# A change to a kernel

A Trainium2 kernel in raw Bass. Each change is traced through the code before it is run; then its result is given, and at the end why.

## The inputs

From the reference program:

~~~python
D_MODEL = 1024
BATCH = 1
SEQ = 512
DEPTH = 2
CHUNK = 64
D_MIX = D_MODEL
A_WIDTH = D_MIX // 4
A_HEADS = 4
A_HEAD_DIM = A_WIDTH // A_HEADS
A_BLOCK = 128
POOL_WINDOWS = (2, 4, 8, 16)
B_WIDTH = D_MIX // 4
B_GROUP_DIM = B_WIDTH // len(POOL_WINDOWS)
C_WIDTH = D_MIX - A_WIDTH - B_WIDTH
C_HEADS = 8
C_HEAD_DIM = C_WIDTH // C_HEADS
ROPE_BASE = 10000.0
IN_COLS = 2 * A_WIDTH + B_WIDTH + 4 * C_WIDTH
D_FF = ((8 * D_MODEL // 3 + 127) // 128) * 128
CONV_WIDTH = 3
EPS = 1e-6
DEPTH_2 = 1
D_RNN = D_MODEL // 2
RNN_BLOCKS = 8
RNN_BLOCK = D_RNN // RNN_BLOCKS
CONV_WIDTH_2 = 4
LRU_C = 8.0
N_HEADS = 8
HEAD_DIM = 64
N_KV = 2
REP = N_HEADS // N_KV
D_ATT = N_HEADS * HEAD_DIM
CMP_LEN = 32
CMP_STRIDE = 16
CMP_HIDDEN = 256
SLC_BLOCK = 64
SLC_TOPK = 16
WINDOW = 512
Q_BLOCK = 64
D_FF_2 = 4 * D_MODEL
NEG = -1e30
FORCED = 1e4
_drawn_inputs = setup_inputs
def setup_inputs(seed=0):
    out = dict(first_inputs(seed))
    for name, value in second_inputs(seed + 1).items():
        if name != "x":
            out[name + "_2"] = value
    return out
def setup_inputs(seed=0):
    import zlib
    import numpy as np
    out = dict(_drawn_inputs(seed))
    spreads = {}
    factors = {'a_vnorm_g': 5.748, 'lru_ba_2': 56.751, 'lru_bx_2': 25.725, 'cmp_pos_k_2': 8.0}
    for name, (base, spread) in spreads.items():
        noise = np.random.default_rng([zlib.crc32(name.encode()), seed]).standard_normal(out[name].shape)
        drawn = base * np.exp(spread * noise) if base else spread * noise
        out[name] = __import__('jax').numpy.asarray(drawn.astype(out[name].dtype))
    for name, factor in factors.items():
        out[name] = (out[name] * factor).astype(out[name].dtype)
    return out
~~~

## The kernel

This version passes the check below. Parts that the changes do not touch are left out, as marked.

~~~python
import numpy as np
import concourse.bass as bass
from concourse import mybir
from contextlib import ExitStack
F32 = mybir.dt.float32
F32R = mybir.dt.float32r
ALU = mybir.AluOpType
ACT = mybir.ActivationFunctionType
AX = mybir.AxisListType
P = 128
S = 512
D = 1024
KT = D // P
# ... lines 14 to 25 left out
RING = 3
# ... lines 27 to 34 left out
FF0 = WO2 + 4
SLABS = FF0 + 2 * NG2
OWN = WO2
# ... lines 38 to 46 left out
PC_RCONV = PC_POSTMLP + 8
# ... lines 48 to 75 left out
def constants():
# ... lines 77 to 96 left out
    for first in range(2):
        for g, w in enumerate(POOL_WINDOWS):
            lag = tb[None, :] - p[:, None]
            cnt = np.minimum(tb + 1, w) if first == 0 else np.full(BANDW, w)
            band[:, first, g] = np.where((lag >= 0) & (lag < w), 1.0 / cnt[None, :], 0.0) - (lag == 0)
# ... lines 102 to 112 left out
def build(nc, weights, ada, params, xin, wsT, bsb_in, bw_in, cst1, cst2, gatew, w2k, w2v_in, lruw, frow_in, yout):
    ctx = ExitStack()
    with ctx:
        top = [16512]
        def at(name, shape, dt, offset):
            return nc.alloc_sbuf_tensor_at(name, shape, dt, offset=offset)
# ... lines 119 to 124 left out
        def sem(name):
            return ctx.enter_context(nc.semaphore(name))
        x = keep("x", [P, KT, S])
        xh = keep("xh", [P, KT, S], F32R)
        xl = keep("xl", [P, KT, S], F32R)
# ... lines 130 to 135 left out
        mod = keep("mod", [P, 48])
# ... lines 137 to 141 left out
        gains = keep("gains", [P, 4, KT])
# ... lines 143 to 187 left out
        t2 = keep("t2", [P, C2_N])
        def c2(name):
            a, w = C2[name]
            return t2[:, a:a + w]
        dup, alibi, slopes, seen = c2("dup"), c2("alibi"), c2("slopes"), c2("seen")
        alibi_c = c2("alibi_c").rearrange("p (i c) -> p i c", c=32)
        gw = keep("gw", [P, KT, 24])
        gwh = keep("gwh", [P, KT, 24], F32R)
        gwl = keep("gwl", [P, KT, 24], F32R)
        w2kp = keep("w2kp", [P, 2, 2, P])
        w2v = keep("w2v", [P, 2, HD])
        lru = keep("lru", [P, 2, 4, P])
        hid = keep("hid", [P, 2, 2, 2, 32])
        hbias = keep("hbias", [P, 4])
        kcT = keep("kcT", [P, 32])
        vcs = keep("vcs", [32, P])
        hraw = keep("hraw", [P, 2, GRP])
        gate_t = keep("gate_t", [24, S])
        gates = keep("gates", [P, NT, 24])
        soft = keep("soft", [P, 4, 18])
        cst = keep("cst", [P, 4, 2 * NT])
        kcv_at = top[0]
        kcv = keep("kcv", [P, 2, S])
# ... lines 211 to 216 stand in the diff
        cx = keep("cx", [P, 4, S])
        big = max(top[0], kcv_at + 40960)
        rr = at("rr", [P, 4, S], F32, big)
        ii = at("ii", [P, 4, S], F32, big + 8192)
        mm = at("mm", [P, 4, S], F32, big + 16384)
        kkh = at("kkh", [P, 2, KKW], F32R, big + 24576)
        kkl = at("kkl", [P, 2, KKW], F32R, big + 24576 + size([P, 2, KKW]))
        assert big + 24576 + 2 * size([P, 2, KKW]) <= 229368, big
        att = at("att", [P, 4, S], F32, big)
        pb = at("pb", [P, 3, 2, S], F32, big + 8192)
        tsl = at("tsl", [P, 2, 2, S], F32, big + 20480)
        pt = at("pt", [P, 2, 2, NT, P], F32, big + 28672)
        ptc = at("ptc", [32, 2, S], F32, big + 36864)
        frow = at("frow", [P, D], F32, big + 16384)
        g1row = at("g1row", [P, D], F32, kcv_at + 36864)
        g3row = at("g3row", [P, D], F32, big + 40960)
        adab_tail = at("adab_tail", [P, ADA_SLABS - LAYERS * NG, KT, GRP], F32, big)
        assert big + 45056 <= 229368, big
        ymix = at("ymix", [P, KT, S], F32, big)
        yg = at("yg", [P, KT, S], F32, big + 16384)
        x2sq = at("x2sq", [P, 2, 2, S], F32, kcv_at + 8192)
        ff_at = kcv_at + 8192
        ah2 = at("ah2", [P, 3, 2, S], F32R, ff_at)
# ... lines 240 to 244 left out
        ps = ctx.enter_context(nc.psum_tensor("ps", [P, 8, S], F32))
        def bank(b):
            return ps[:, b, :]
        raw_loaded = [sem(f"raw_loaded{s}") for s in range(RING)]
        hi_made = sem("hi_made")
        slab_split = sem("slab_split")
        late_split = sem("late_split")
# ... lines 252 to 267 left out
        nt_ready, nh_ready, nl_ready = sem("nt_ready"), sem("nh_ready"), sem("nl_ready")
# ... lines 269 to 286 left out
        down_done, ffn_added = sem("down_done"), sem("ffn_added")
        ada_loaded, ada_done, ada_evac = sem("ada_loaded"), sem("ada_done"), sem("ada_evac")
        ada_term, ada_summed = sem("ada_term"), sem("ada_summed")
        xf_ready = sem("xf_ready")
        gains_ready = sem("gains_ready")
        zeroed = sem("zeroed")
        gwh_ready, gw_split = sem("gwh_ready"), sem("gw_split")
        proj2_evac = sem("proj2_evac")
        dup_ready, kkh_ready, kk_split = sem("dup_ready"), sem("kkh_ready"), sem("kk_split")
        gates_sig, gates_ready = sem("gates_sig"), sem("gates_ready")
        hbias_ready, hid_ready = sem("hbias_ready"), sem("hid_ready")
        kcv_ready, kcv_evac = sem("kcv_ready"), sem("kcv_evac")
        hraw_ready, hraw_turned = sem("hraw_ready"), sem("hraw_turned")
        gate_sum, gates_turned, gates_kept = sem("gate_sum"), sem("gates_turned"), sem("gates_kept")
        rnn_low = sem("rnn_low")
        cx_init, cx_mid, cx_done = sem("cx_init"), sem("cx_mid"), sem("cx_done")
        lru_ready, sig_ready, th_ready, sqrt_ready = sem("lru_ready"), sem("sig_ready"), sem("th_ready"), sem("sqrt_ready")
        ix_ready = sem("ix_ready")
        decay_ready, aa_ready, uu_ready, scan_ready, rnn_ready = (sem("decay_ready"), sem("aa_ready"), sem("uu_ready"),
                                                              sem("scan_ready"), sem("rnn_ready"))
        staged2, s2_done, sc_done, exp_done, rs_ready, p_ready = (sem("staged2"), sem("s2_done"), sem("sc_done"),
                                                                 sem("exp_done"), sem("rs_ready"), sem("p_ready"))
        cmp_step = sem("cmp_step")
# ... lines 310 to 316 stand in the diff
        x2sq_ready, x2sd_ready, r2_ready, r2_diag = sem("x2sq_ready"), sem("x2sd_ready"), sem("r2_ready"), sem("r2_diag")
        rl_ready, ab_ready, ah2_ready, act2_split = sem("rl_ready"), sem("ab_ready"), sem("ah2_ready"), sem("act2_split")
        down2_done, y2_added = sem("down2_done"), sem("y2_added")
        stored = sem("stored")
        block = ctx.enter_context(nc.Block())
        tensor_counts = (ada_done,)
        scalar_counts = (rl_ready, ah2_ready)
        vector_counts = (ada_evac, ada_summed, up_scaled, conv_done, ffn_added, a_ready, act_split, y2_added, act2_split, ab_ready)
        def past(eng, s, n):
            eng.wait_ge(s, n + 1)
        def col(i, n=1):
            return prm[:, i:i + n] if isinstance(i, int) else prm[:, bass.ds(i, n)]
        def cols(t, i, n):
            return t[:, i:i + n] if isinstance(i, int) else t[:, bass.ds(i, n)]
        ws_f = ws[:, :, :].rearrange("p a b -> p (a b)")
        mix_bank = (0, 4, 2, 6)
        s_units = ((0,), (1, 3), (2,))
        s_banks = ((0, 1), (4, 5), (6, 7), (4, 5))
        s_cols = (0, 0, 0, 384)
        soffs = (0, 512, 1024, 896)
        mean_bank = (3, 3, 3, 2)
        halves = (slice(0, HD), slice(HD, P))
        UNITS = 4 * 9
# ... lines 340 to 346 left out
        def _(sp):
# ... lines 348 to 350 left out
            def cols_dram(n):
                return weights[n, :, :] if isinstance(n, int) else weights[bass.ds(n, 1), :, :].rearrange("a p c -> p (a c)")
# ... lines 353 to 356 left out
                sp.dma_start(x[:, 2 * i:2 * i + 2, :], xin[:, 2 * i:2 * i + 2, :]).then_inc(x_loaded[i], 16)
            sp.dma_start(raw[:, 0, half:SLABW], weights[0, :, half:SLABW]).then_inc(raw_loaded[0], 16)
            sp.dma_start(x[:, 4:KT, :], xin[:, 4:KT, :]).then_inc(x_loaded[2], 16)
            load(1, 1)
            load(2, 2)
            sp.dma_start(ws[:, :, :], wsT).then_inc(ws_loaded, 16)
            with sp.Fori(1, SLABS // RING) as i:
                for s in range(RING):
                    load(i * RING + s, s)
            for n in range(SLABS // RING * RING, SLABS):
                load(n, n % RING)
            for o in range(KT):
                b = half_of(o)
                sp.wait_ge(x2_ready, KT + o + 1)
                sp.dma_start(yout[:, b, :], x[:, b, :]).then_inc(stored, 16)
            sp.wait_ge(stored, 16 * KT)
        @block.gpsimd
        def _(pool):
            def low(n, s):
                pool.wait_ge(hi_made, n + 1)
                pool.tensor_tensor(wl[:, s, :], raw[:, s, :], wh[:, s, :].bitcast(F32), ALU.subtract).then_inc(late_split, 1)
            for n in range(OWN, OWN + 3):
                low(n, n % RING)
# ... lines 380 to 390 stand in the diff
                    low(i * RING + s, s)
            for n in range(SLABS // RING * RING, SLABS):
                low(n, n % RING)
        @block.tensor
        def _(pe):
            pe.sem_inc(slab_used, RING)
            for s in tensor_counts:
                pe.sem_inc(s, 1)
            def product(out, w_hi, w_lo, m_hi, m_lo, start, stop):
                pe.matmul(out, w_hi, m_hi, start=start, stop=False)
                pe.matmul(out, w_hi, m_lo, start=False, stop=False)
                return pe.matmul(out, w_lo, m_hi, start=False, stop=stop)
# ... lines 403 to 409 stand in the diff
                    pe.wait_ge(*(ready or split(n)))
                order = [(m, i) for m in ms for i in range(len(kts))]
                if fresh is not None or free is not None:
                    order.sort(key=lambda o: o[1])
                for m, i in order:
                    if first and m == 0 and i == 0:
                        pe.wait_ge(first_split, 1)
                    if first and m == 0 and i == KT // 2:
                        pe.wait_ge(*split(n))
                    if fresh is not None and m == 0:
                        pe.wait_ge(fresh[0], fresh[1] + i + 1)
                    kt = kts[i]
                    w = slice(kt * GRP + m * P, kt * GRP + m * P + P)
                    last = product(bank(b0 + m), wh[:, s, w], wl[:, s, w], xh[:, kt, :], xl[:, kt, :],
                                   start and i == 0, stop and i == len(kts) - 1)
                    if half is not None and m == 0 and i == len(kts) - 1:
                        last.then_inc(half, 1)
                    elif free is not None and m == 1 and i < len(kts) - 1:
                        last.then_inc(free, 1)
                if stop and ms[-1] == 1:
                    last.then_inc(slab_used, 1)
            def slab_tm(n, s, b0):
                pe.wait_ge(*split(n))
                for i in range(NT):
                    out = ps[:, b0 + i // 2, (i % 2) * GRP:(i % 2 + 1) * GRP]
                    tok = slice(i * P, (i + 1) * P)
                    for kt in range(KT):
                        w = slice(kt * GRP, (kt + 1) * GRP)
                        last = product(out, xh[:, kt, tok], xl[:, kt, tok], wh[:, s, w], wl[:, s, w], kt == 0, kt == KT - 1)
# ... lines 439 to 464 left out
            for l in range(LAYERS):
# ... lines 466 to 471 left out
                for c in range(W_IN):
                    if c >= 3:
                        evacuated(c - 3)
                    if c in fm_slabs:
                        slab_fm(n0 + c, c % RING, 2 * (c % 3), fresh=(nl_ready, l * 2 * KT) if c == 0 else None,
                                first=c == 0 and l == 0)
# ... lines 478 to 585 left out
                def up(j, n, s, fresh=None):
                    past(pe, up_scaled, l * 4 * NG + j * 4 - 2 if fresh is None else l * 4 * NG)
                    slab_fm(n, s, 0, fresh, ready=(slab_split, n + 1))
# ... lines 589 to 591 left out
                    slab_fm(n + 1, (s + 1) % RING, 2, ready=(slab_split, n + 2))
                def down(j, par, n, s):
                    past(pe, act_split, l * 2 * NG + j * 2 + 2)
                    pe.wait_ge(slab_split, n + 1)
# ... lines 596 to 604 left out
                up(0, n0 + MLP0, MLP0 % RING, fresh=(nl_ready, l * 2 * KT + KT))
# ... lines 606 to 615 left out
            def turn_x(half, t, b):
                for i in range(4):
                    last = pe.transpose(ps[:, b, i * P:(i + 1) * P], x[:, 4 * half + i, tokens(t)], ident)
                last.then_inc(xt_done, 1)
# ... lines 620 to 631 left out
            def project(c, ms=(0, 1)):
# ... lines 633 to 639 left out
                else:
                    slab_fm(n, n % RING, 2 * (c % 2), fresh=(nl_ready, 4 * KT) if c == 0 else None, ms=ms)
# ... lines 642 to 704 left out
            for kt in range(KT):
                last = product(ps[0:24, 4, :], gwh[:, kt, :], gwl[:, kt, :], xh[:, kt, :], xl[:, kt, :], kt == 0, kt == KT - 1)
# ... lines 707 to 784 left out
            def out_tokens(n, f, i, kts, start, stop):
                s = n % RING
                for c, kt in enumerate(kts):
                    w = slice((kt % 4) * S, (kt % 4 + 1) * S)
                    last = product(bank(NT * f + i), xh[:, kt, tokens(i)], xl[:, kt, tokens(i)], wh[:, s, w], wl[:, s, w],
# ... lines 790 to 825 left out
                pe.wait_ge(r2_diag, t + 1)
                turned_over((0, 1, 2, 3, 4, 5), (t,))
            turned_over((6, 7), (0, 1))
            pe.wait_ge(r2_diag, 3)
            turned_over(range(KT), (2,))
            pe.wait_ge(r2_diag, 4)
            for kt in range(KT):
                turn_x2(kt, 3).then_inc(xt_done, 1)
            def up2(g, n, s, fresh=None):
                past(pe, rl_ready, g * 2)
                slab_fm(n, s, 0, fresh)
            def down2_part(o, par, s, start, stop):
                i, f = divmod(o, 2)
                for kt in range(2):
                    w = slice(kt * D + f * S, kt * D + f * S + S)
                    last = product(bank(2 + o % 4), ah2[:, par, kt, tokens(i)], al2[:, par, kt, tokens(i)], wh[:, s, w], wl[:, s, w],
                                   start and kt == 0, stop and kt == 1)
                return last
            def down2(g, par, n, s):
                past(pe, act2_split, g * 2 + 2)
                pe.wait_ge(*split(n))
                past(pe, y2_added, g * 8)
                for o in range(KT):
# ... lines 849 to 855 stand in the diff
                    up2(it * 3 + (1 + v), n, (FF0 + 1 + 2 * v) % RING)
                    down2(it * 3 + v, v, n + 1, (FF0 + 2 + 2 * v) % RING)
            for g in range(NG2 - 3, NG2):
                n = FF0 - 1 + 2 * g
                up2(g, n, n % RING)
                if g < NG2 - 1:
                    down2(g - 1, (g - 1) % 3, n + 1, (n + 1) % RING)
            last_two = ((NG2 - 2, SLABS - 2), (NG2 - 1, SLABS - 1))
            def last_part(o, which):
                g, n = last_two[which]
                return down2_part(o, g % 3, n % RING, which == 0, which == 1)
            past(pe, act2_split, 2 * NG2 - 2)
            pe.wait_ge(*split(SLABS - 2))
            past(pe, y2_added, KT * (NG2 - 2))
            for o in range(4):
                last_part(o, 0)
            past(pe, act2_split, 2 * NG2)
            pe.wait_ge(*split(SLABS - 1))
            for o in range(4):
                last_part(o, 1).then_inc(down2_done, 1)
            for o in range(4, KT):
                past(pe, y2_added, KT * (NG2 - 2) + o - 3)
                last_part(o, 0)
                last_part(o, 1).then_inc(down2_done, 1)
        @block.scalar
        def _(act):
# ... lines 882 to 885 left out
            def high(n, s, third):
                act.wait_ge(raw_loaded[s], third * 16 + 16)
                act.activation(wh[:, s, :], raw[:, s, :], ACT.Copy).then_inc(hi_made, 1)
# ... lines 889 to 892 left out
            def square(nk, i, buf, src, th, gain=1.0):
                if i >= 2:
                    act.wait_ge(sq_added, th * (KT - 2) + max(1, i - 2))
                act.activation(buf[:, i % 2, :], src[:, i, :], ACT.Square, scale=gain).then_inc(sq_ready, 1)
            def root(th):
                act.wait_ge(sum_done, th + 1)
                act.activation(std[:, :], bank(7), ACT.Sqrt, bias=eps[:, :], scale=1.0 / D).then_inc(std_ready, 1)
            def root_tokens(th):
                act.wait_ge(sum_done, th + 1)
                act.activation(inv_tok[:, 0, :], ps[:, 7, 0:NT], ACT.Sqrt, bias=eps[:, :], scale=1.0 / D).then_inc(std_ready, 1)
            def flatten(n):
                act.dma_start(rows[n, :].rearrange("(k p) -> p k", p=P), gains[:, n, :], allow_slow_non_contiguous=True).then_inc(row_moved, 16)
# ... lines 905 to 907 left out
            def highs(sk, buf, shift):
                for i in range(KT):
                    act.wait_ge(nt_ready, (sk - 2 * LAYERS) * KT + i + 1)
                    act.activation(xh[:, i, :], buf[:, i % 2, :], ACT.Identity, bias=mod[:, shift + i:shift + i + 1])\
                       .then_inc(nh_ready, 1)
            def high_x(i, gain):
                act.activation(xh[:, i, :], x[:, i, :], ACT.Copy, scale=gain).then_inc(nh_ready, 1)
            half = SLABW // 2
            act.wait_ge(first_loaded, 16)
            act.activation(wh[:, 0, 0:half], raw[:, 0, 0:half], ACT.Copy).then_inc(first_hi, 1)
            act.wait_ge(params_loaded, 16)
            for i in range(KT):
                if i in (0, 2, 4):
                    act.wait_ge(x_loaded[i // 2], 16)
                if i == 4:
                    act.wait_ge(raw_loaded[0], 16)
                    act.activation(wh[:, 0, half:SLABW], raw[:, 0, half:SLABW], ACT.Copy).then_inc(hi_made, 1)
# ... lines 925 to 930 left out
            for l in range(LAYERS):
# ... lines 932 to 947 left out
                act.activation(rtok[:, :], ps[:, 7, 0:NT], ACT.Copy).then_inc(rt_ready, 1)
                act.wait_ge(rt_ready, l + 1)
                def evacuate_tokens(c):
                    used(n0 + c)
                    for i in range(NT):
                        src = ps[:, 2 * (c % 3) + i // 2, (i % 2) * GRP:(i % 2 + 1) * GRP]
                        dst = va[:, i, :] if c == 1 else xb[:, i, :] if c == 2 else vr[:, i, (c - 7) * GRP:(c - 6) * GRP]
                        last = act.activation(dst, src, ACT.Gelu_apprx_tanh if c == 1 else ACT.Copy, scale=rtok[:, i:i + 1])
# ... lines 956 to 962 left out
                act.activation(vss[:, 1, :], vss[:, 0, :], ACT.Sqrt, bias=eps[:, :], scale=1.0 / GRP).then_inc(vstd_ready, 1)
                for c in range(2, W_IN):
# ... lines 965 to 974 left out
                    if c == 3 and l == 0:
                        act.activation(silu_c[:, :], col(PC_C, KT), ACT.Silu).then_inc(silu_c_ready, 1)
                        act.wait_ge(lru_step, 1)
                        act.activation(lru_c[:, 1, :], lru_c[:, 0, :], ACT.Exp, scale=-1.0).then_inc(lru_exp, 1)
# ... lines 979 to 985 left out
                    if c == 8:
                        for pair in range(2):
                            act.wait_ge(pool_ready, l * 2 + pair + 1)
                            act.activation(pooled[:, pair, :], bank(6 + pair), ACT.Copy).then_inc(pooled_ready, 1)
                for j in range(2):
                    act.wait_ge(ya_ready, l * 2 + j + 1)
                    act.activation(xh[:, j, :], ya[:, j, :], ACT.Copy).then_inc(mix_hi, 1)
                for j in range(2):
                    act.wait_ge(yb_ready, l * 2 + j + 1)
                    act.activation(xh[:, 2 + j, :], bank(2 + j), ACT.Copy, scale=col(l * PC_LN + (PC_L + 10 + j))).then_inc(mix_hi, 1)
                def keep_values(p):
                    act.wait_ge(pv_done, l * 4 + p + 1)
                    act.activation(y[:, p, :], bank(2), ACT.Copy).then_inc(y_evac, 1)
# ... lines 999 to 1005 left out
                def deviation(p):
                    act.wait_ge(var_ready, l * 4 + p + 1)
                    act.activation(k[:, p, :], bank(6 + p % 2), ACT.Sqrt, bias=eps[:, :]).then_inc(gsd_ready, 1)
                def high_gated(p):
                    act.wait_ge(gm_ready, l * 4 + p + 1)
                    act.activation(xh[:, 4 + p, :], y[:, p, :], ACT.Copy).then_inc(mix_hi, 1)
# ... lines 1012 to 1027 left out
                def ada_load(a):
                    past(act, ada_summed, a)
                    act.dma_start(adab[:, :, :].rearrange("p k c -> p (k c)"),
                                  ada[a, :, :] if isinstance(a, int) else ada[bass.ds(a, 1), :, :].rearrange("a p c -> p (a c)")).then_inc(ada_loaded, 16)
# ... lines 1032 to 1054 left out
                def conv_tap(r, j):
                    c = l * PC_CONVN + j * 16 + (PC_CONV + r * 4)
                    past(act, up_scaled, l * 4 * NG + j * 4 + r + 1)
                    act.activation(cv[:, r, :], upb[:, r, :], ACT.Identity, bias=col(c + 3), scale=col(c + 2)).then_inc(cv_init, 1)
                def mlp_step(j, base, thirds, c, par):
# ... lines 1060 to 1070 left out
                    for r in range(2):
                        past(act, a_ready, l * 2 * NG + j * 2 + r + 1)
                        act.activation(ah[:, par, r, :], ab[:, r, :], ACT.Copy).then_inc(ah_ready, 1)
# ... lines 1074 to 1100 left out
            act.activation(inv_tok[:, 3, :], inv_tok[:, 2, :], ACT.Sqrt, bias=eps[:, :], scale=1.0 / D).then_inc(std_ready, 1)
            act.wait_ge(gains_ready, 2)
            flatten(1)
            highs(4, nt2, shift=0)
            act.wait_ge(tables_loaded, 16 * 9)
            act.activation(gwh[:, :, :], gw[:, :, :], ACT.Copy).then_inc(gwh_ready, 1)
# ... lines 1107 to 1110 left out
            def keep_projection(c):
                used(PROJ[c])
                b0 = 2 * (c % 2)
                for m in range(2):
                    if c == 0:
                        last = act.activation(kcv[:, m, :], bank(b0 + m), ACT.Copy)
                    elif c == 1:
                        last = act.activation(ksw[:, m, :], bank(b0 + m), ACT.Copy)
                    elif c == 2:
                        last = act.activation(vv[:, 2 * m:2 * m + 2, :], ps[:, b0 + m, :].rearrange("p (i d) -> p i d", i=2), ACT.Copy)
                    elif c in (3, 4):
                        i = 2 * (c - 3) + m
                        act.activation(cx[:, i, :], bank(b0 + m), ACT.Identity, bias=col(PC_RCONV + 5 * i + 4),
                                       scale=col(PC_RCONV + 5 * i + 3)).then_inc(cx_init, 1)
                    elif c in (5, 6):
                        last = act.activation(gg[:, 2 * (c - 5) + m, :], bank(b0 + m), ACT.Gelu_apprx_tanh)
                    else:
                        last = act.activation(q2[:, 2 * (c - 7) + m, :], bank(b0 + m), ACT.Copy, scale=-HD ** -0.5)
                if c not in (3, 4):
                    last.then_inc(proj2_evac, 1)
            def recurrent_sigmoids(which, tiles):
                for i in tiles:
                    n = 4 * which + i
                    act.wait_ge(lru_ready, n + 1)
                    act.activation((rr, ii)[which][:, i, :], bank(4 + n % 2), ACT.Sigmoid, bias=col((PC_BA, PC_BX)[which] + i))\
                       .then_inc(sig_ready, 1)
            def keep_hidden(kv):
                used(CMP[2 * kv + 1])
                act.activation(hraw[0:2 * CMPC, kv, :], ps[0:2 * CMPC, 6, 0:GRP], ACT.Copy).then_inc(hraw_ready, 1)
            def hidden(kv):
                act.wait_ge(hraw_turned, kv + 1)
                for m in range(2):
                    act.activation(hbias[:, 2 * kv + m:2 * kv + m + 1], ps[:, 7, m * P + POS_COL:m * P + POS_COL + 1], ACT.Copy)\
                       .then_inc(hbias_ready, 1)
                act.wait_ge(hbias_ready, 2 * kv + 2)
                for m in range(2):
                    for g in range(2):
                        act.activation(hid[:, kv, m, g, 0:N_CMP], ps[:, 7, m * P + g * CMPC:m * P + g * CMPC + N_CMP],
                                       ACT.Gelu_apprx_tanh, bias=hbias[:, 2 * kv + m:2 * kv + m + 1]).then_inc(hid_ready, 1)
# ... lines 1150 to 1156 left out
            for kv in range(2):
                for g in range(2):
                    act.wait_ge(dup_ready, 2 * kv + g + 1)
                    act.activation(kkh[0:HD, kv, KKG * g:KKG * g + S], ps[0:HD, 4 + 2 * kv + g, :], ACT.Copy)
                    act.activation(kkh[HD:P, kv, KKG * g:KKG * g + S - 1], ps[HD:P, 4 + 2 * kv + g, 1:S], ACT.Copy)
                    act.activation(kkh[:, kv, KKG * g + S:KKG * g + S + 31:2], col(PC_POS + 16 * kv, 16), ACT.Copy).then_inc(kkh_ready, 1)
# ... lines 1163 to 1176 left out
            for i in range(4):
                act.activation(mm[:, i, :], rr[:, i, :], ACT.Tanh, scale=lru_c[:, 5, i:i + 1]).then_inc(th_ready, 1)
            after(CMP[1])
            act.wait_ge(th_ready, 4)
            for i in range(4):
                act.activation(rr[:, i, :], rr[:, i, :], ACT.Exp, scale=lru_c[:, 4, i:i + 1]).then_inc(decay_ready, 1)
            for i in range(4):
                act.activation(mm[:, i, :], mm[:, i, :], ACT.Sqrt, scale=-1.0).then_inc(sqrt_ready, 1)
# ... lines 1185 to 1202 left out
            act.activation(std[:, :], bank(6), ACT.Sqrt, bias=eps[:, :], scale=2.0 / D).then_inc(std4_ready, 1)
            hidden(1)
            over_partitions(g3row, 3)
            def stage(r):
                for g in range(2):
                    act.activation(tsl[:, r % 2, g, :], alibi, ACT.Copy, scale=slopes[:, r + 4 * g:r + 4 * g + 1]).then_inc(staged2, 1)
            def exps(U):
                v = U % 9
                if v < 8:
                    w = (v % 4 + 1) * P
                    for g in range(2):
                        act.wait_ge(sc_done, unit_signals(U) - (1 - g))
                        at = 2 * v + g
                        act.activation(pb[:, U % 3, g, 0:w], pb[:, U % 3, g, 0:w], ACT.Exp, bias=soft[:, 0, at:at + 1], scale=-1.0,
                                       accum_out=soft[:, 1, at:at + 1]).then_inc(exp_done, 1)
                else:
                    act.wait_ge(sc_done, unit_signals(U))
                    act.activation(pb[:, U % 3, :, 0:P], pb[:, U % 3, :, 0:P], ACT.Exp, scale=-1.0).then_inc(exp_done, 1)
            def keep_turned(U):
# ... lines 1222 to 1225 left out
                if v < 8:
                    w = (v % 4 + 1) * P
                    act.activation(pt[:, U % 2, :, 0:v % 4 + 1, :], ps[:, 4:6, 0:w].rearrange("p g (j t) -> p g j t", t=P), ACT.Copy)                       .then_inc(pt_evac, 1)
                else:
                    act.activation(ptc[0:N_CMP, :, :], ps[0:N_CMP, 4:6, :], ACT.Copy).then_inc(pt_evac, 1)
            def heads_out(r):
                act.wait_ge(values_used, 9 * r + 9)
                act.activation(att[:, r, :], bank(6 + r % 2), ACT.Copy).then_inc(att_evac, 1)
# ... lines 1234 to 1238 left out
            act.activation(kcT[:, 0:N_CMP], ps[:, 7, 0:N_CMP], ACT.Copy).then_inc(kcv_evac, 1)
            act.activation(vcs[0:N_CMP, :], ps[0:N_CMP, 7, P:2 * P], ACT.Copy).then_inc(kcv_evac, 1)
            for U in range(UNITS):
# ... lines 1242 to 1247 left out
                if U in (5, 6, 7, 10):
                    i = (5, 6, 7, 10).index(U)
                    act.wait_ge(nt4_ready, i + 1)
                    act.activation(xh[:, i, :], gg[:, i, :], ACT.Copy).then_inc(nh4_ready, 1)
# ... lines 1252 to 1263 left out
            act.activation(std[:, :], bank(7), ACT.Sqrt, bias=eps[:, :], scale=2.0 / D).then_inc(std4_ready, 1)
            for i in range(4):
                act.wait_ge(nt4_ready, 4 + i + 1)
                act.activation(xh[:, 4 + i, :], nt2[:, i % 2, :], ACT.Copy).then_inc(nh4_ready, 1)
# ... lines 1268 to 1270 left out
                act.activation(sqb2[:, t % 2, :], bank(NT * f + t), ACT.Square, accum_out=tn[:, f, t:t + 1]).then_inc(ysq_ready, 1)
            def y_deviation(t):
                if t < 3:
                    act.wait_ge(yw_done, t + 1)
                else:
                    used(WO2 + 3)
                y_square(1, t)
                act.wait_ge(ysq_ready, 4 + t + 1)
                act.wait_ge(y_part, 1)
                act.activation(tn[:, 2, t:t + 1], tn[:, 1, t:t + 1], ACT.Sqrt, bias=tn[:, 0, 4 + t:5 + t], scale=1.0 / D).then_inc(ysd_ready, 1)
            def x2_deviation(t):
                act.wait_ge(x2_ready, 2 * t + 2)
                act.activation(x2sq[:, t % 2, :, :], x[:, t:t + NT + 1:NT, :], ACT.Square, accum_out=tn[:, 3, t:t + 1]).then_inc(x2sq_ready, 1)
                act.wait_ge(x2sq_ready, t + 1)
                act.activation(tn[:, 3, 4 + t:5 + t], tn[:, 3, t:t + 1], ACT.Sqrt, bias=eps[:, :], scale=1.0 / D).then_inc(x2sd_ready, 1)
            for n in (WO2, WO2 + 1):
                used(n)
                after(n)
            used(WO2 + 2)
            for t in range(NT):
                y_square(0, t)
            y_deviation(0)
            for t in range(1, NT):
                y_deviation(t)
# ... lines 1295 to 1303 stand in the diff
                past(act, ab_ready, g * 2)
                past(act, ah2_ready, g * 2)
                for r in range(2):
                    act.activation(rl[:, r, :], bank(r), ACT.Relu).then_inc(rl_ready, 1)
                for r in range(2):
                    past(act, rl_ready, g * 2 + r + 1)
                    act.activation(ah2[:, par, r, :], rl[:, r, :], ACT.Square).then_inc(ah2_ready, 1)
                if n_s is not None:
                    high(n + RING, n_s, thirds)
            relu_step(0, FF0, (FF0 + RING) // RING, FF0 % RING, 0)
            with act.Fori(0, (NG2 - 1) // 3 - 1) as it:
                for v in range(3):
                    c = FF0 + 1 + 2 * v
                    n = it * 6 + c
                    relu_step(it * 3 + (1 + v), n, it * 2 + (c + RING) // RING, c % RING, (1 + v) % 3)
                    used(n + 1)
                    high(n + 1 + RING, (c + 1) % RING, it * 2 + (c + 1 + RING) // RING)
            for g in range(NG2 - 3, NG2):
                n = FF0 - 1 + 2 * g
                relu_step(g, n, (n + RING) // RING, n % RING if n + RING < SLABS else None, g % 3)
                if g < NG2 - 1:
                    used(n + 1)
                    after(n + 1)
            for t in range(NT):
# ... lines 1328 to 1333 left out
                act.activation(tn[:, 2, 4 + t:5 + t], tn[:, 1, 4 + t:5 + t], ACT.Sqrt, bias=tn[:, 0, 4 + t:5 + t], scale=1.0 / D).then_inc(ysd_ready, 1)
        @block.vector
        def _(dve):
# ... lines 1337 to 1376 left out
            def low_x(sk, gain, tiles=tuple(range(KT))):
                for i in tiles:
                    dve.wait_ge(nh_ready, sk * KT + i + 1)
                    dve.scalar_tensor_tensor(xl[:, i, :], x[:, i, :], gain(i), xh[:, i, :].bitcast(F32), ALU.mult, ALU.subtract)\
                       .then_inc(nl_ready, 1)
            def normalise(sk, buf, gain, shift, by):
                def low(i):
                    dve.wait_ge(nh_ready, sk * KT + i + 1)
                    dve.scalar_tensor_tensor(xl[:, i, :], buf[:, i % 2, :], mod[:, shift + i:shift + i + 1],
                                             xh[:, i, :].bitcast(F32), ALU.add, ALU.subtract).then_inc(nl_ready, 1)
                for i in range(KT):
                    if i >= 2:
                        dve.wait_ge(nl_ready, sk * KT + i - 1)
                    dve.scalar_tensor_tensor(buf[:, i % 2, :], x[:, i, :], gain(i), by, ALU.mult, ALU.mult).then_inc(nt_ready, 1)
                    if i >= 1:
                        low(i - 1)
                low(KT - 1)
# ... lines 1394 to 1404 left out
            def ada_out(a):
                past(dve, ada_done, a + 1)
                dve.tensor_tensor(cols(mod, a * 2, 2), ps[:, 7, 0:2], col(a * 2 + PC_ADAB, 2), ALU.add).then_inc(ada_evac, 1)
            def low_slab(n, s):
                dve.wait_ge(hi_made, n + 1)
                dve.tensor_tensor(wl[:, s, :], raw[:, s, :], wh[:, s, :].bitcast(F32), ALU.subtract).then_inc(slab_split, 1)
            half = SLABW // 2
            dve.wait_ge(first_hi, 1)
            dve.tensor_tensor(wl[:, 0, 0:half], raw[:, 0, 0:half], wh[:, 0, 0:half].bitcast(F32), ALU.subtract).then_inc(first_split, 1)
            low_x(0, lambda i: col(PC_L + i), range(4))
            dve.wait_ge(hi_made, 1)
            dve.tensor_tensor(wl[:, 0, half:SLABW], raw[:, 0, half:SLABW], wh[:, 0, half:SLABW].bitcast(F32), ALU.subtract)\
               .then_inc(slab_split, 1)
            low_x(0, lambda i: col(PC_L + i), range(4, KT))
            low_slab(1, 1)
            for i in range(1, KT - 1):
                add_square(0, 0, i, sqb)
            low_slab(2, 2)
            dve.wait_ge(ws_loaded, 16)
            dve.memset(ws[HD:P, :, 0:HD], 0.0).then_inc(constants_set, 1)
            for l in range(LAYERS):
                n0 = l * LAYER_SLABS
                def ahead(c):
                    low_slab(n0 + c + RING, (c + RING) % RING)
# ... lines 1429 to 1491 left out
                def centre(p):
                    dve.wait_ge(mean_ready, l * 4 + p + 1)
                    dve.tensor_tensor(y[:, p, :], y[:, p, :], bank(mean_bank[p]), ALU.subtract).then_inc(yc_ready, 1)
# ... lines 1495 to 1505 left out
                def low_gated(p):
                    dve.wait_ge(mix_hi, l * 8 + p + 5)
                    dve.tensor_tensor(xl[:, 4 + p, :], y[:, p, :], xh[:, 4 + p, :].bitcast(F32), ALU.subtract).then_inc(mix_split, 1)
                decayed(0)
                for j in range(2):
                    dve.wait_ge(mix_hi, l * 8 + j + 3)
                    dve.scalar_tensor_tensor(xl[:, 2 + j, :], bank(2 + j), col(l * PC_LN + (PC_L + 10 + j)),
                                             xh[:, 2 + j, :].bitcast(F32), ALU.mult, ALU.subtract).then_inc(mix_split, 1)
                decayed(1)
                for j in range(2):
                    dve.wait_ge(mix_hi, l * 8 + j + 1)
                    dve.tensor_tensor(xl[:, j, :], ya[:, j, :], xh[:, j, :].bitcast(F32), ALU.subtract).then_inc(mix_split, 1)
# ... lines 1518 to 1545 left out
                def turned_low(tiles):
                    low_x(l * 2 + 1, lambda i: col(l * PC_LN + (PC_L + 16 + i)), tiles)
# ... lines 1548 to 1559 left out
                turned_low(range(6))
                add_mixed(6)
                add_mixed(7)
                turned_low((6, 7))
# ... lines 1564 to 1590 left out
                def gate_low(j, par, r):
                    dve.wait_ge(ah_ready, l * 2 * NG + j * 2 + r + 1)
                    dve.tensor_tensor(al[:, par, r, :], ab[:, r, :], ah[:, par, r, :].bitcast(F32), ALU.subtract).then_inc(act_split, 1)
# ... lines 1594 to 1613 left out
                with dve.Fori(0, (NG - 1) // 2) as it:
                    for v in range(2):
# ... lines 1616 to 1626 left out
                        low_slab(n + 1, MLP0 % RING)
                        ada_sum(l * NG + j, adab, l * NG + j + 1)
                        low_slab(n + 2, (MLP0 + 1) % RING)
# ... lines 1630 to 1633 left out
                        low_slab(n + 3, (MLP0 + 2) % RING)
# ... lines 1635 to 1638 left out
                def next_norm(o):
# ... lines 1640 to 1643 left out
                    if o == 5:
                        low_slab(n0 + LAYER_SLABS + 1, (LAYER_SLABS + 1) % RING)
                low_slab(n0 + LAYER_SLABS, LAYER_SLABS % RING)
                add_down(NG - 1, n0 + (LAYER_SLABS - 1), next_norm)
                if l == 0:
                    for i in range(1, KT - 1):
                        add_square(l * 2 + 2, l * 2 + 2, i, sqb)
                    low_slab(n0 + LAYER_SLABS + 2, (LAYER_SLABS + 2) % RING)
            past(dve, ada_evac, LAYERS * NG)
            def fold(n, scale, g):
                dve.scalar_tensor_tensor(gains[:, n, :], mod[:, scale:scale + KT], 1.0, col(g, KT), ALU.add, ALU.mult).then_inc(gains_ready, 1)
            for n, (scale, g) in enumerate(((8, PC_PREMIX), (16, PC_POSTMIX), (32, PC_PREMLP))):
                fold(n, scale, g)
            dve.wait_ge(gains_ready, 1)
            dve.tensor_tensor(gains[:, 0, :], gains[:, 0, :], col(PC_FINAL, KT), ALU.mult).then_inc(gains_ready, 1)
# ... lines 1659 to 1675 left out
            normalise(4, nt2, lambda i: gains[:, 0, i:i + 1], shift=0, by=bank(6))
            def token_major(half, b0):
                dve.wait_ge(xt_done, 4 * half + 4)
# ... lines 1679 to 1684 left out
            dve.tensor_tensor(gwl[:, :, :], gw[:, :, :], gwh[:, :, :].bitcast(F32), ALU.subtract).then_inc(gw_split, 1)
            def low2(i):
                low_slab(B2 + i, (B2 + i) % RING)
# ... lines 1688 to 1696 left out
            for kv in range(2):
                for g in range(2):
                    dve.wait_ge(kkh_ready, 2 * kv + g + 1)
                    b = 4 + 2 * kv + g
                    dve.tensor_tensor(kkl[0:HD, kv, KKG * g:KKG * g + S], ps[0:HD, b, :], kkh[0:HD, kv, KKG * g:KKG * g + S].bitcast(F32), ALU.subtract)
                    dve.tensor_tensor(kkl[HD:P, kv, KKG * g:KKG * g + S - 1], ps[HD:P, b, 1:S], kkh[HD:P, kv, KKG * g:KKG * g + S - 1].bitcast(F32), ALU.subtract)
                    dve.tensor_tensor(kkl[:, kv, KKG * g + S:KKG * g + S + 31:2], col(PC_POS + 16 * kv, 16), kkh[:, kv, KKG * g + S:KKG * g + S + 31:2].bitcast(F32),
                                      ALU.subtract).then_inc(kk_split, 1)
# ... lines 1705 to 1759 left out
            def attention_norm():
# ... lines 1761 to 1763 left out
                def low4(i):
                    dve.wait_ge(nh4_ready, 4 + i + 1)
                    dve.tensor_tensor(xl[:, 4 + i, :], nt2[:, i % 2, :], xh[:, 4 + i, :].bitcast(F32), ALU.subtract).then_inc(nl4_ready, 1)
                for i in range(4):
                    if i >= 2:
                        dve.wait_ge(nl4_ready, i - 1)
                    dve.scalar_tensor_tensor(nt2[:, i % 2, :], att[:, i, :], col(PC_NATT + i), rstd[:, :], ALU.mult, ALU.mult)\
# ... lines 1771 to 1774 left out
            def minima(U):
# ... lines 1776 to 1781 left out
                if v < 8:
                    w = (v % 4 + 1) * P
                    for g in range(2):
                        at = 2 * v + g
                        dve.memset(soft[:, 3, at:at + 1], 0.0)
                        dve.tensor_tensor_reduce(out=pb[:, U % 3, g, 0:w], in0=ps[:, 2 * (U % 2) + g, 0:w], in1=tsl[:, r % 2, g, S - w:S],
                                                 scale=1.0, scalar=3e38, op0=ALU.add, op1=ALU.min,
                                                 accum_out=soft[:, 0, at:at + 1]).then_inc(sc_done, 1)
                else:
# ... lines 1791 to 1800 left out
                    dve.tensor_tensor(blocks(U), blocks(U), over_blocks(cst[:, 0, :]), ALU.subtract).then_inc(sc_done, 1)
# ... lines 1802 to 1838 left out
                dve.wait_ge(ysd_ready, t + 1)
                dve.reciprocal(tn[:, 2, 4 + t:5 + t], tn[:, 2, t:t + 1]).then_inc(yi_ready, 1)
                dve.wait_ge(yi_ready, t + 1)
                dve.wait_ge(yg_ready, 4 + t + 1)
                for f in range(2):
                    b = NT * f + t
                    dve.scalar_tensor_tensor(x[:, b, :], yg[:, b, :], tn[:, 2, 4 + t:5 + t], x[:, b, :], ALU.mult, ALU.add).then_inc(x2_ready, 1)
            def second_scale(t):
                dve.wait_ge(x2sd_ready, t + 1)
                dve.reciprocal(tn[:, 1, 4 + t:5 + t], tn[:, 3, 4 + t:5 + t]).then_inc(r2_ready, 1)
                dve.wait_ge(r2_ready, t + 1)
                dve.tensor_scalar(rstd[:, tokens(t)], ident, tn[:, 1, 4 + t:5 + t], None, ALU.mult).then_inc(r2_diag, 1)
            dve.wait_ge(row_moved, 32)
            dve.wait_ge(xf_ready, 8)
            for t in range(NT):
                y_gained(0, t)
            dve.tensor_scalar(tn[:, 0, 4:8], tn[:, 0, 0:4], 1.0 / D, EPS, ALU.mult, ALU.add).then_inc(y_part, 1)
            y_gained(1, 0)
            residual(0)
            for t in range(1, NT):
                y_gained(1, t)
                residual(t)
                second_scale(t - 1)
# ... lines 1862 to 1876 stand in the diff
                past(dve, rl_ready, g * 2 + r + 1)
                dve.tensor_tensor(ab2[:, r, :], rl[:, r, :], rl[:, r, :], ALU.mult).then_inc(ab_ready, 1)
            def relu_low(g, par, r):
                past(dve, ab_ready, g * 2 + r + 1)
                past(dve, ah2_ready, g * 2 + r + 1)
                dve.tensor_tensor(al2[:, par, r, :], ab2[:, r, :], ah2[:, par, r, :].bitcast(F32), ALU.subtract).then_inc(act2_split, 1)
            def add_down2(g, n, between):
                for o in range(KT):
                    if o < KT - 1:
                        dve.wait_ge(down2_done, g * (KT - 1) + o + 1)
                    else:
                        dve.wait_ge(slab_used, n + 1 + RING)
                    dve.tensor_tensor(ymix[:, o, :], ymix[:, o, :], bank(2 + o % 4), ALU.add).then_inc(y2_added, 1)
                    between(o)
            for r in range(2):
                relu_square(0, r)
            for r in range(2):
                relu_low(0, 0, r)
            with dve.Fori(0, NG2 // 3 - 1) as it:
                for v in range(3):
                    def activation(o):
                        if o in (1, 2):
                            relu_square(it * 3 + (1 + v), o - 1)
                        if o in (3, 4):
                            relu_low(it * 3 + (1 + v), (1 + v) % 3, o - 3)
                    add_down2(it * 3 + v, it * 6 + (FF0 + 2 + 2 * v), activation)
            for g in range(NG2 - 3, NG2 - 1):
                def activation(o):
                    if o in (1, 2):
                        relu_square(g, o - 1)
                    if o in (3, 4):
                        relu_low(g, g % 3, o - 3)
                add_down2(g - 1, FF0 + 2 * g, activation)
# ... lines 1910 to 2051 left out
~~~

## The check

Each version is built for the chip and then run in the instruction-level simulator with its race detector on. The run must end, and the outputs must be finite and agree with the reference within bounds. A version can fail by a data race, a semaphore race, a deadlock, NaN or inf, wrong values, a read of memory that it has not written, or a refusal by the build. The simulator fills memory that was never written with NaN and refuses most reads of bytes that still belong to an earlier tile.

## Change 1, to the kernel above

~~~diff
--- before.py
+++ after.py
@@ -211,6 +211,7 @@
         vv = keep("vv", [P, NT, GRP])
         sqb2 = at("sqb2", [P, 2, S], F32, kcv_at)
         nt2 = at("nt2", [P, 2, S], F32, kcv_at + 4096)
+        nt4 = at("nt4", [P, 4, S], F32, kcv_at)
         ksw = keep("ksw", [P, 2, S])
         q2 = keep("q2", [P, 4, S])
         gg = keep("gg", [P, 4, S])
@@ -310,7 +311,7 @@
         t_done, pt_evac, values_used, att_evac = sem("t_done"), sem("pt_evac"), sem("values_used"), sem("att_evac")
         sq4_ready, sq4_used, std4_ready, rstd4_ready = sem("sq4_ready"), sem("sq4_used"), sem("std4_ready"), sem("rstd4_ready")
         nt4_ready, nh4_ready, nl4_ready = sem("nt4_ready"), sem("nh4_ready"), sem("nl4_ready")
-        xt_done = sem("xt_done")
+        xt_done, nt_odd = sem("xt_done"), sem("nt_odd")
         row_moved = sem("row_moved")
         yw_done, yg_ready, ysq_ready, y_part = sem("yw_done"), sem("yg_ready"), sem("ysq_ready"), sem("y_part")
         ysd_ready, yi_ready, x2_ready = sem("ysd_ready"), sem("yi_ready"), sem("x2_ready")
@@ -380,11 +381,12 @@
             for i in range(4):
                 pool.wait_ge(nh4_ready, i + 1)
                 pool.tensor_tensor(xl[:, i, :], gg[:, i, :], xh[:, i, :].bitcast(F32), ALU.subtract).then_inc(rnn_low, 1)
-            first = -(-(OWN + 3) // RING)
             low(OWN + 3, (OWN + 3) % RING)
             pool.wait_ge(nt4_ready, 8)
             pool.memset(ymix[:, :, :], 0.0).then_inc(zeroed, 1)
-            for n in range(OWN + 4, first * RING):
+            low(FF0, FF0 % RING)
+            first = -(-(FF0 + 2) // RING)
+            for n in range(FF0 + 2, first * RING):
                 low(n, n % RING)
             with pool.Fori(first, SLABS // RING) as i:
                 for s in range(RING):
@@ -403,7 +405,9 @@
             def split(n):
                 if isinstance(n, int) and n < OWN:
                     return slab_split, n + 1
-                return late_split, n + (1 - OWN)
+                if isinstance(n, int) and n <= FF0:
+                    return late_split, n + (1 - OWN)
+                return late_split, n - OWN
             def slab_fm(n, s, b0, fresh=None, half=None, kts=tuple(range(KT)), start=True, stop=True, first=False, free=None, ready=None,
                         ms=(0, 1)):
                 if not first:
@@ -849,7 +853,9 @@
                     if o >= 4:
                         past(pe, y2_added, g * 8 + o - 3)
                     down2_part(o, par, s, True, True).then_inc(down2_done if o < KT - 1 else slab_used, 1)
+            pe.wait_ge(nt_odd, 1)
             up2(0, FF0, FF0 % RING, fresh=(nl_ready, 5 * KT))
+            pe.wait_ge(slab_split, OWN + 1)
             with pe.Fori(0, NG2 // 3 - 1) as it:
                 for v in range(3):
                     n = it * 6 + (FF0 + 1 + 2 * v)
@@ -1295,9 +1301,15 @@
                 x2_deviation(t - 1)
             x2_deviation(3)
             after(WO2 + 2)
-            for i in range(KT):
-                act.wait_ge(nt_ready, KT + i + 1)
-                act.activation(xh[:, i, :], nt2[:, i % 2, :], ACT.Copy).then_inc(nh_ready, 1)
+            for i in range(1, KT, 2):
+                act.wait_ge(xt_done, KT + i + 1)
+                if i >= 4:
+                    act.wait_ge(nl_ready, 5 * KT + i - 3)
+                act.activation(nt4[:, i % 4, :], bank(i), ACT.Identity, bias=mod[:, 24 + i:25 + i], scale=gains[:, 2, i:i + 1]).then_inc(nt_odd, 1)
+                act.wait_ge(nt_ready, KT + i // 2 + 1)
+                act.activation(xh[:, i - 1, :], nt4[:, (i - 1) % 4, :], ACT.Copy).then_inc(nh_ready, 1)
+                act.wait_ge(nt_odd, i // 2 + 1)
+                act.activation(xh[:, i, :], nt4[:, i % 4, :], ACT.Copy).then_inc(nh_ready, 1)
             after(FF0 - 1)
             def relu_step(g, n, thirds, n_s, par):
                 used(n)
@@ -1862,15 +1874,20 @@
             second_scale(3)
             def turned_low(i):
                 dve.wait_ge(nh_ready, 5 * KT + i + 1)
-                dve.tensor_tensor(xl[:, i, :], nt2[:, i % 2, :], xh[:, i, :].bitcast(F32), ALU.subtract).then_inc(nl_ready, 1)
-            for i in range(KT):
+                dve.tensor_tensor(xl[:, i, :], nt4[:, i % 4, :], xh[:, i, :].bitcast(F32), ALU.subtract).then_inc(nl_ready, 1)
+            def scaled(i):
                 dve.wait_ge(xt_done, KT + i + 1)
-                if i >= 2:
-                    dve.wait_ge(nl_ready, 5 * KT + i - 1)
-                dve.tensor_scalar(nt2[:, i % 2, :], bank(i), gains[:, 2, i:i + 1], mod[:, 24 + i:25 + i], ALU.mult, ALU.add).then_inc(nt_ready, 1)
-                if i >= 1:
-                    turned_low(i - 1)
-            turned_low(KT - 1)
+                if i >= 4:
+                    dve.wait_ge(nl_ready, 5 * KT + i - 3)
+                dve.tensor_scalar(nt4[:, i % 4, :], bank(i), gains[:, 2, i:i + 1], mod[:, 24 + i:25 + i], ALU.mult, ALU.add).then_inc(nt_ready, 1)
+            scaled(0)
+            for i in range(0, KT, 2):
+                if i + 2 < KT:
+                    scaled(i + 2)
+                turned_low(i)
+                turned_low(i + 1)
+                if i == 2:
+                    low_slab(FF0 + 1, (FF0 + 1) % RING)
             dve.wait_ge(zeroed, 2)
             def relu_square(g, r):
                 past(dve, act2_split, g * 2)
~~~

### Trace

1. The diff, hunk by hunk.
 - `nt4`, [P,4,S] F32, is added at `kcv_at` (8192 bytes), over `sqb2` and `nt2`.
 - A new semaphore `nt_odd`.
 - Pool: `low(FF0)` comes after the memset, FF0+1 is skipped, and `first` is recomputed from FF0+2.
 - PE `split(n)`: `late_split` counts drop by one for n > FF0 and for loop values.
 - PE: a wait on `nt_odd` before `up2(0)`, and on `slab_split` OWN+1 after it.
 - ACT: odd tiles are scaled out of `bank(i)` into `nt4`, then the highs are made in pairs.
 - DVE: even tiles are scaled by `scaled`, lows read `nt4`, and `low_slab(FF0+1)` is placed at i == 2.

2. Bytes of `nt4`. `kcv` is 2·512·4 = 4096 bytes and `vv` is 4·256·4 = 4096 (GRP is 256, as `(i % 2) * GRP` in a 512-wide bank implies). So `nt4` ends at `kcv_at + 8192`, where `x2sq` and `ah2` begin. Slots 0 and 1 are `sqb2`; slots 2 and 3 are `nt2`. No allocation grows.

3. Does an old access still touch slots 0 and 1? `y_square` on ACT writes `sqb2[:, t % 2, :]`. ACT waits `ysq_ready, 4 + t + 1`, with 8 at t = 3, before giving `ysd_ready`. DVE waits `ysd_ready, t + 1` in the residual, with 4 at t = 3, and only then reaches `scaled(0)`. ACT's own write of slot 1 follows that same `ysq_ready` 8 wait. Ordered on both engines.

4. Slots 2 and 3: the last printed users of `nt2` are the attention norm's highs on ACT (`nh4_ready`) and `low4` on DVE (`nl4_ready`). DVE's lows waited for `nh4_ready`, which covers ACT's highs, and DVE's later waits on its own `yi_ready` cover the lows themselves, so slot 2 is free for DVE. ACT writes slot 3 after `used(WO2 + 3)`, and the output product on PE consumes the `xl` tiles those lows produced. PE's wait on `nl4_ready` is in left-out lines, but that consumption is unchanged.

5. Reuse inside the eight tiles. ACT i = 5 overwrites slot 1 after `nl_ready` 5·KT+2, which is `turned_low(1)`; that waited for `nh_ready` 5·KT+2, ACT's own read. i = 7 waits 5·KT+4, tile 3. DVE `scaled(4)` waits 5·KT+1, tile 0; `scaled(6)` waits 5·KT+3, tile 2. Each slot's two readers, the high and the low, precede the overwrite.

6. Can the pair of engines lock?
 - DVE issues scaled 0, scaled 2, low 0, low 1, scaled 4, low 2, low 3, `low_slab`, scaled 6, low 4, low 5, low 6, low 7.
 - ACT trip i = 1: scale 1, wait `nt_ready` KT+1 (scaled 0), high 0, wait `nt_odd` 1, high 1. The earlier count of KT comes from `normalise(4)`, whose reader `highs(4, ...)` starts at zero.
 - Trip i = 3 needs KT+2 (scaled 2), already issued before low 0.
 - Trip i = 5 needs low 1, then KT+3 (scaled 4), whose `nl_ready` wait is for low 0.
 - Trip i = 7 needs low 3 and KT+4 (scaled 6), which DVE issues after `low_slab(FF0+1)`.

 That slab waits `hi_made` FF0+2. ACT's `after(WO2 + 2)` precedes the loop; by the printed pattern it makes the high of WO2+2+RING = FF0+1. So the count arrives without needing trip 7. No cycle.

7. PSUM. PE increments `xt_done` on each kt's last transpose. The Trainium skill's TensorE page states that matmuls complete in program order, so KT+i+1 covers all four token blocks of bank i. DVE reads even banks and ACT odd ones, so no bank has two readers. Does `up2(0)`, writing banks 0 and 1, meet a reader? With `fresh`, m = 0 and m = 1 both begin after `nl_ready` 5·KT+1. That implies `scaled(0)` is done, but not ACT's read of bank 1. The added `pe.wait_ge(nt_odd, 1)` covers exactly that. Banks 2 to 5 are first written by `down2(0)`, after `up2(0)` has waited `nl_ready` 5·KT+8, hence `nh_ready` +8, hence `nt_odd` 4. Closed.

8. Split counts. Pool makes OWN to OWN+3 (counts 1 to 4), FF0 = OWN+4 (count 5), then FF0+2 = OWN+6 (count 6 = n − OWN), and so on by one. For FF0 the int branch gives 5. For FF0+1 in the loop, `late_split` ≥ 5 holds trivially, and the separate `slab_split` OWN+1 wait protects it. Slabs 0 to OWN−1 each add one to `slab_split` on DVE, as `split` for n < OWN requires, so OWN+1 is `low_slab(FF0 + 1)` itself.

9. Does the pool loop repeat or skip a slab? In the old code OWN % 3 = 0 would have split OWN+3 twice, so the remainder is 1 or 2. Remainder 1: FF0+2 ≡ 1, first·3 = FF0+4, and the range gives FF0+2 and FF0+3. Remainder 2: first·3 = FF0+3, and the range gives FF0+2. The loop continues from first·3 in both cases.

10. The slot `(FF0+1) % RING` of `wl`. Its previous reader is slab FF0−2 = WO2+2; ACT's `used(WO2 + 2)` precedes the high, and DVE waits for that high. The next writer through `wl` is pool with FF0+4, after ACT's high for it, which follows `used(FF0+1)`; PE used that slab only after `slab_split`. The wait guarding SP's raw reload is left out. Its loop is uniform over all slabs and unedited, and ACT's high follows it.

11. New operands on ACT: `activation` Identity with a [P,1] bias and scale, reading fp32 PSUM, is the form used for `cx`. `gains[:, 2]` is DVE's third fold and `mod[:, 24 + i]` came from `ada_out`. ACT's visible `gains_ready` wait is 2, which alone does not name the third fold. ACT later waits on `nt_ready` and `y_part`, raised by DVE long after, and VectorE is a strict FIFO per the Trainium skill's TensorE page on queues. The value is `scale*in + bias`, the same as the removed `tensor_scalar`.

12. Weighing: slot reuse, banks, counts and progress close, mostly on printed waits. The riskiest new access is ACT's read of bank 1 beside `up2(0)`, closed by `pe.wait_ge(nt_odd, 1)`. Next is the DVE-made slab FF0+1, closed by `pe.wait_ge(slab_split, OWN + 1)`. What remains is the unprinted SP wait and the cross-engine cover of `gains[:, 2]`. The forecast is that the check is met.

Verdict before the run: it passes the check (chance of passing: 87 in 100).

### Result

The version passed the check. It also gave the right result on a Trainium2 chip.

## Why change 1 passed

A near version failed with a data race:

~~~text
PsumBankConflict: PSUM bank conflict (core 0): PE WRITE(ps) and the earlier Activation READ(ps) both use PSUM bank 1, partitions 0-31, and nothing orders them: the earlier instruction is Activation instruction #767 and engine PE is only synchronized with Activation instructions through #766.
Prior Instruction I-7695 : ACT Activation wait:S[xt_done]>=10 out=[dt.float32@nt2_112_set+512:[[1024, 128], [1, 512]]] in=[dt.float32@ps_set+512:[[4096, 128], [1, 512]], dt.float32@mod_57_set+25:[[48, 128], [1, 1]], dt.float32@gains_63_set+17:[[32, 128], [1, 1]], 0] func=ActivationFunctionType.Identity  update:S[nt_odd]++1
[cut]
~~~

From that version to this one (the hunks that bear on the fault; 2 others are left out):

~~~diff
--- before.py
+++ after.py
@@ -853,4 +854,5 @@
                         past(pe, y2_added, g * 8 + o - 3)
                     down2_part(o, par, s, True, True).then_inc(down2_done if o < KT - 1 else slab_used, 1)
+            pe.wait_ge(nt_odd, 1)
             up2(0, FF0, FF0 % RING, fresh=(nl_ready, 5 * KT))
             pe.wait_ge(slab_split, OWN + 1)
@@ -1300,14 +1302,13 @@
             x2_deviation(3)
             after(WO2 + 2)
-            for i in range(KT):
-                if i % 2 == 0:
-                    act.wait_ge(nt_ready, KT + i // 2 + 1)
-                else:
-                    act.wait_ge(xt_done, KT + i + 1)
-                    if i >= 2:
-                        act.wait_ge(nl_ready, 5 * KT + i - 1)
-                    act.activation(nt2[:, 1, :], bank(i), ACT.Identity, bias=mod[:, 24 + i:25 + i], scale=gains[:, 2, i:i + 1]).then_inc(nt_odd, 1)
-                    act.wait_ge(nt_odd, i // 2 + 1)
-                act.activation(xh[:, i, :], nt2[:, i % 2, :], ACT.Copy).then_inc(nh_ready, 1)
+            for i in range(1, KT, 2):
+                act.wait_ge(xt_done, KT + i + 1)
+                if i >= 4:
+                    act.wait_ge(nl_ready, 5 * KT + i - 3)
+                act.activation(nt4[:, i % 4, :], bank(i), ACT.Identity, bias=mod[:, 24 + i:25 + i], scale=gains[:, 2, i:i + 1]).then_inc(nt_odd, 1)
+                act.wait_ge(nt_ready, KT + i // 2 + 1)
+                act.activation(xh[:, i - 1, :], nt4[:, (i - 1) % 4, :], ACT.Copy).then_inc(nh_ready, 1)
+                act.wait_ge(nt_odd, i // 2 + 1)
+                act.activation(xh[:, i, :], nt4[:, i % 4, :], ACT.Copy).then_inc(nh_ready, 1)
             after(FF0 - 1)
             def relu_step(g, n, thirds, n_s, par):
~~~

The place that could most easily have broken is PSUM bank 1. `up2(0)` writes banks 0 and 1, while ACT now reads bank 1 itself: `act.activation(nt4[:, i % 4, :], bank(i), ...)` at i = 1.

PE's older gate is `nl_ready` 5·KT+1. That is `turned_low(0)`, which waits for ACT's high of tile 0.

In the near version ACT made that high before scaling tile 1. The message fits: the reader waits `S[xt_done]>=10` (KT+2), raises `nt_odd`, and is #767, while PE is synchronized only through #766, likely the high of tile 0. Nothing ordered PE's write after the read.

Two edits close this. `pe.wait_ge(nt_odd, 1)` waits on that very read. The ACT loop also now issues the scaling of tile 1 before the high of tile 0, so by the message's way of counting, the old gate reaches past the read as well. Either edit alone was not run.

The deciding rule, that two engines on one bank and quadrant must be ordered, comes from the message and the Trainium skill's PSUM page.

Slot reuse in `nt4` holds through the `nl_ready` waits, and slab FF0+1 through `pe.wait_ge(slab_split, OWN + 1)`.

The trace in hindsight. The forecast was right. Step 7 decided it and named the pair in the near version's message. One phrase there is false: that the gate "implies `scaled(0)` is done, but not ACT's read of bank 1". In this version ACT issues that read before the high of tile 0, so by the message's count the gate covers it; the phrase fits the near version.

Recounted and right: slot reuse at +1, +2, +3 and +4, `nt_ready` KT+1 to KT+4, late counts 5 and 6, and both remainders of the pool range.

Step 6 rested on the left-out body of `after`, and step 10 on the left-out SP wait; the pass settles both for the checker. The chip result was also right.

To carry over. When a PSUM read moves to another engine, recheck the gate of the next PE writer of that bank: find which instruction of the new reader it reaches, and whether the read is issued before or after that one.
